# A change to a kernel

A Trainium2 kernel in Tile for eight cores. Each change is traced through the code before it is run; then its result is given, and at the end why.

## The inputs

From the reference program:

~~~python
D_MODEL = 1024
BATCH = 1
SEQ = 256
DEPTH = 2
GRID_W = 64
CTX_LEN = 256
N_HEADS = 8
Q_LORA = 256
KV_LORA = 128
QK_NOPE = 64
QK_ROPE = 32
V_HEAD = 64
ATT_WIDTH = N_HEADS * V_HEAD
ATT_SCALE = (QK_NOPE + QK_ROPE) ** -0.5
ROPE_BASE = 10000.0
Q_BLOCK = 128
FOURIER_WIDTH = 256
POOL_WINDOWS = (2, 4, 8, 16)
POOL_GROUP = 64
POOL_WIDTH = POOL_GROUP * len(POOL_WINDOWS)
N_BRANCH = 3
IN_WIDTH = Q_LORA + KV_LORA + QK_ROPE + FOURIER_WIDTH + POOL_WIDTH + N_BRANCH * D_MODEL
SPLITS = (Q_LORA, Q_LORA + KV_LORA, Q_LORA + KV_LORA + QK_ROPE,
          Q_LORA + KV_LORA + QK_ROPE + FOURIER_WIDTH,
          Q_LORA + KV_LORA + QK_ROPE + FOURIER_WIDTH + POOL_WIDTH)
PEER_HEADS = 8
N_KEYS = 128
N_EXPERTS = N_KEYS * N_KEYS
PEER_QDIM = 256
PEER_TOPK = 16
TOKEN_BLOCK = 128
EPS = 1e-6
kernel_name = "hybrid_mla_fnet_pool_peer_dit"
_drawn_inputs = setup_float32
def setup_float32(seed: int = 0) -> dict:
    key = jax.random.key(0)
    ks = jax.random.split(key, 25)
    D = D_MODEL
    def n(k, shape, s):
        return jax.random.normal(k, shape, jnp.float32) * s
    return {
        "x": n(ks[0], (BATCH, SEQ, D), 1.0),
        "c": n(ks[1], (BATCH, D), 1.0),
        "ctx": n(ks[2], (BATCH, CTX_LEN, D), 1.0),
        "c_ctx": n(ks[3], (D,), 1.0),
        "w_mod": n(ks[4], (DEPTH, D, 6 * D), 0.5 * D ** -0.5),
        "b_mod": n(ks[5], (DEPTH, 6 * D), 0.01),
        "norm1_g": 1.0 + n(ks[6], (DEPTH, D), 0.02),
        "norm2_g": 1.0 + n(ks[7], (DEPTH, D), 0.02),
        "w_in": n(ks[8], (DEPTH, D, IN_WIDTH), D ** -0.5),
        "b_gate": n(ks[9], (DEPTH, N_BRANCH * D), 0.01),
        "q_norm_g": 1.0 + n(ks[10], (DEPTH, Q_LORA), 0.02),
        "w_uq": n(ks[11], (DEPTH, Q_LORA, N_HEADS * (QK_NOPE + QK_ROPE)), Q_LORA ** -0.5),
        "kv_norm_g": 1.0 + n(ks[12], (DEPTH, KV_LORA), 0.02),
        "w_ukv": n(ks[13], (DEPTH, KV_LORA, N_HEADS * (QK_NOPE + V_HEAD)), KV_LORA ** -0.5),
        "w_oa": n(ks[14], (DEPTH, ATT_WIDTH, D), ATT_WIDTH ** -0.5),
        "w_ob": n(ks[15], (DEPTH, FOURIER_WIDTH, D), FOURIER_WIDTH ** -0.5),
        "w_grp": n(ks[16], (DEPTH, len(POOL_WINDOWS), POOL_GROUP, POOL_GROUP), POOL_GROUP ** -0.5),
        "pool_scale": 1.0 + n(ks[17], (DEPTH, POOL_WIDTH), 0.02),
        "w_oc": n(ks[18], (DEPTH, POOL_WIDTH, D), POOL_WIDTH ** -0.5),
        "w_out": n(ks[19], (DEPTH, D, D), D ** -0.5),
        "w_pq": n(ks[20], (DEPTH, D, PEER_HEADS * PEER_QDIM), D ** -0.5),
        "peer_keys": n(ks[21], (DEPTH, PEER_HEADS, 2, N_KEYS, PEER_QDIM // 2), (PEER_QDIM // 2) ** -0.5),
        "peer_down": n(ks[22], (DEPTH, N_EXPERTS, D), D ** -0.5),
        "peer_up": n(ks[23], (DEPTH, N_EXPERTS, D), PEER_HEADS ** -0.5),
        "final_g": 1.0 + n(ks[24], (D,), 0.02),
    }
def setup_float32(seed=0):
    import zlib
    import numpy as np
    out = dict(_drawn_inputs(seed))
    spreads = {}
    factors = {'ctx': 3.859,
     'b_mod': 3.771,
     'norm1_g': 6.151,
     'norm2_g': 34.944,
     'b_gate': 8.0,
     'q_norm_g': 8.0,
     'kv_norm_g': 8.0,
     'pool_scale': 8.0,
     'final_g': 8.174}
    for name, (base, spread) in spreads.items():
        noise = np.random.default_rng([zlib.crc32(name.encode()), seed]).standard_normal(out[name].shape)
        drawn = base * np.exp(spread * noise) if base else spread * noise
        out[name] = __import__('jax').numpy.asarray(drawn.astype(out[name].dtype))
    for name, factor in factors.items():
        out[name] = (out[name] * factor).astype(out[name].dtype)
    return out
def setup_inputs():
    return {k: jnp.asarray(v).astype(jnp.bfloat16) for k, v in setup_float32(0).items()}
~~~

## The kernel

This version passes the check below. Parts that the changes do not touch are left out, as marked.

~~~python
import math
import numpy as np
import ml_dtypes
import concourse.bass as bass
from concourse import mybir
F32 = mybir.dt.float32
BF = mybir.dt.bfloat16
U32 = mybir.dt.uint32
I32 = mybir.dt.int32
ALU = mybir.AluOpType
AF = mybir.ActivationFunctionType
AX = mybir.AxisListType
GROUPS = [list(range(8))]
EPS = 1e-6
SCALE = 96 ** -0.5
def input_shard_spec():
    a = ("core_a", "core_b", "hbm")
    return {
        "x": (None, a, None),
        "ctx": (None, a, None),
        "w_mod": (None, None, a),
        "b_mod": (None, a),
        "w_uq": (None, None, a),
        "w_ukv": (None, None, a),
        "peer_down": (None, a, None),
        "peer_up": (None, a, None),
    }
def _constants():
# ... lines 29 to 35 left out
    C, S = np.cos(ang) / 16, np.sin(ang) / 16
# ... lines 37 to 41 left out
    B = np.zeros((4, 256, 256))
# ... lines 43 to 77 left out
    c["iom"] = np.tile(np.arange(128)[None, :, None], (128, 1, 8)).astype(bf)
    c["io16"] = np.tile(np.arange(16)[None, :, None], (128, 1, 16)).astype(bf)
# ... lines 80 to 84 left out
    mk = np.zeros((128, 6))
# ... lines 86 to 90 left out
def kernel(tc, ins, outs):
    nc = tc.nc
    V, S, PE, GP, SY = nc.vector, nc.scalar, nc.tensor, nc.gpsimd, nc.sync
    pid = SY.partition_id()
    con = {k: nc.inline_tensor(v, name="kc_" + k) for k, v in _constants().items()}
    with (
        tc.tile_pool(name="cst", bufs=1) as cp,
        tc.tile_pool(name="main", bufs=1) as mp,
        tc.tile_pool(name="wk", bufs=2) as wk,
        tc.tile_pool(name="ps", bufs=8, space=bass.MemoryType.PSUM) as pp,
        tc.manual_schedule(engines={mybir.EngineType.DVE, mybir.EngineType.SP, mybir.EngineType.Activation, mybir.EngineType.PE}),
    ):
        def psum(dt=F32, shape=(128, 512)):
            return pp.tile(list(shape), dt, tag="ps", name="ps")
        def slot(tag, *shape, dt=BF):
            return mp.tile(list(shape), dt, tag="slot" + tag, name="slot" + tag)
        def exchange(out, in_, repeat=None, rearrange=None, sizes=None):
            with tc.collective(replica_groups=GROUPS, shared_outs=[out], sems=1) as cc:
                (sem,) = cc.sems
                kw = dict(repeat=repeat) if repeat else dict(rearrange=rearrange)
                inc = cc.remote_dma_broadcast_einops(out, in_, remote_sem=sem, sizes=sizes, **kw)
                cc.wait_inc(sem, inc, acquire=[out])
        def gather(out, in_):
            exchange(out, in_, repeat="R p f -> S p R f")
        def a2a(out, in_):
            exchange(out, in_, rearrange="R p S f -> S p R f")
        def warm(n):
            ps = psum()
            for i in range(n):
                PE.matmul(ps[:, :], lhsT=idb[:], rhs=ones[:].rearrange("p a b -> p (a b)").bitcast(BF)[:, 0:512], start=True, stop=True)
        scr = cp.tile([1, 64], F32, name="scr")
        nscr = [0]
        def after(ap):
            n = nscr[0] % 64
            nscr[0] += 1
            a = ap if ap.dtype == F32 else ap.bitcast(F32)
            SY.dma_start(out=scr[0:1, n:n + 1], in_=a)
        def load_wmod(l, ta, tb):
            s_ = ins["w_mod"][l].rearrange("(k p) c -> p k c", p=128)
            SY.dma_start(out=ta[:, :, 0:256], in_=s_[:, :, 0:256])
            SY.dma_start(out=ta[:, :, 256:512], in_=s_[:, :, 256:512])
            SY.dma_start(out=tb, in_=s_[:, :, 512:768])
            return [ta, tb]
        def k8(t, w_):
            return t.rearrange("p (k c) -> p k c", c=w_)
        vc = cp.tile([16, 128], BF, name="vc")
        vrow = [cp.tile([28, 128], BF, name="vrowa"), cp.tile([34, 128], BF, name="vrowb")]
        vrb = cp.tile([6, 128], BF, name="vrb")
        xin = slot("A", 64, 1024)
        idb = cp.tile([128, 128], BF, name="idb")
        SY.dma_start(out=xin[0:32, :], in_=ins["x"][0])
        SY.dma_start(out=xin[32:64, :], in_=ins["ctx"][0])
        S.dma_start(out=idb[:], in_=con["idb"][:, :])
        S.dma_start(out=vc[0:8, :], in_=ins["c"][0].rearrange("(a b) -> a b", b=128))
        S.dma_start(out=vc[8:16, :], in_=ins["c_ctx"][:].rearrange("(a b) -> a b", b=128))
# ... lines 146 to 156 left out
        def cap(name):
            h = con[name]
            return h[tuple(slice(None) for _ in h.shape)]
        def cload(name, shape, dt, src=None):
            t = cp.tile(shape, dt, name="k_" + name)
            SY.dma_start(out=t[:], in_=cap(name) if src is None else src)
            return t
        wts = {}
        def load_z(l):
            wzc = slot("C", 128, 8, 416)
            win = ins["w_in"][l].rearrange("(k p) c -> p k c", p=128)
            SY.dma_start(out=wzc[:], in_=win[:, :, 0:416])
            wuqb = wk.tile([128, 2, 128], BF, tag="wuq", name="wuq")
            SY.dma_start(out=wuqb[:, :, 0:96], in_=ins["w_uq"][l].rearrange("(r p) c -> p r c", p=128))
            wukv = wk.tile([128, 128], BF, tag="wukv", name="wukv")
            SY.dma_start(out=wukv[:], in_=ins["w_ukv"][l])
            wts.setdefault(l, {}).update(wzc=wzc, wuq=wuqb, wukv=wukv)
        def load_zf(l):
            wzf = slot("D", 128, 8, 512)
            SY.dma_start(out=wzf[:], in_=ins["w_in"][l].rearrange("(k p) c -> p k c", p=128)[:, :, 416:928])
            wts[l]["wzf"] = wzf
        def load_gate(l):
            t = slot("E", 128, 8, 3, 128)
            win = ins["w_in"][l].rearrange("(k p) c -> p k c", p=128)
            for b in range(3):
                SY.dma_start(out=t[:, :, b, :], in_=win[:, :, bass.ds(pid * 128 + 928 + 1024 * b, 128)])
            wts[l]["wg"] = t
        def load_oa(l):
            woa = slot("K", 128, 4, 1024)
            s_ = ins["w_oa"][l].rearrange("(r j p) d -> j r p d", r=8, j=4)
            for r in range(8):
                SY.dma_start(out=woa[16 * r:16 * r + 16], in_=ins["w_oa"][l][64 * r:64 * r + 64, :].rearrange("(j p) d -> p j d", p=16))
            wts[l]["woa"] = woa
        def load_obc(l):
            t = slot("L", 128, 2, 2, 1024)
            SY.dma_start(out=t[:, 0], in_=ins["w_ob"][l].rearrange("(k p) c -> p k c", p=128))
            SY.dma_start(out=t[:, 1], in_=ins["w_oc"][l].rearrange("(k p) c -> p k c", p=128))
            wts[l]["obc"] = t
        def load_out(l, c2):
            t = slot("MN"[c2], 128, 8, 512)
            SY.dma_start(out=t[:], in_=ins["w_out"][l].rearrange("(k p) c -> p k c", p=128)[:, :, c2 * 512:(c2 + 1) * 512])
            wts[l].setdefault("wo", []).append(t)
        def load_keys(l):
            t = slot("F", 128, 16, 128)
            SY.dma_start(out=t[:], in_=ins["peer_keys"][l].rearrange("h q k d -> k (h q) d"))
            wts[l]["keys"] = t
        def load_pq(l, c4):
            t = slot("CDBE"[c4], 128, 8, 512)
            SY.dma_start(out=t[:], in_=ins["w_pq"][l].rearrange("(k p) c -> p k c", p=128)[:, :, c4 * 512:(c4 + 1) * 512])
            wts[l].setdefault("pq", []).append(t)
        def load_down(l, q):
            t = slot("IJGH"[q], 128, 4, 1024)
            SY.dma_start(out=t[:], in_=ins["peer_down"][l].rearrange("(i p) d -> p i d", p=128)[:, 4 * q:4 * q + 4, :])
            wts[l].setdefault("down", []).append(t)
        def load_up(l, q):
            t = slot("KLMN"[q], 128, 16, 256)
            SY.dma_start(out=t[:], in_=ins["peer_up"][l].rearrange("(i p) d -> p i d", p=128)[:, :, 256 * q:256 * q + 256])
            wts[l].setdefault("up", []).append(t)
# ... lines 215 to 217 left out
        ones = cp.tile([128, 3, 128], F32, name="ones")
        for i, n_ in enumerate((1024, 256, 128)):
            V.memset(ones[:, i], 1.0 / n_)
        epst = cp.tile([128, 1], F32, name="epst")
        V.memset(epst[:], EPS)
        zc = cp.tile([128, 8, 32], F32, name="zc")
        V.memset(zc[:], 0.0)
        wgB = cp.tile([128, 2, 2, 128], BF, name="wgB")
# ... lines 226 to 228 left out
        vcT = cp.tile([128, 16], F32, name="vcT")
        V.tensor_copy(out=vcT[:], in_=pvc[:, :])
        th = cp.tile([128, 16], F32, name="th")
        S.activation(out=th[:], in_=vcT[:], func=AF.Tanh, scale=0.5)
        sil = cp.tile([128, 16], F32, name="sil")
        V.scalar_tensor_tensor(out=sil[:], in0=th[:], scalar=1.0, in1=vcT[:], op0=ALU.add, op1=ALU.mult)
        V.tensor_scalar(sil[:], sil[:], 0.5, None, op0=ALU.mult)
        cst = cp.tile([128, 8, 4], BF, name="cst")
        V.tensor_copy(out=cst[:, :, 0:2], in_=sil[:].rearrange("p (s k) -> p k s", s=2))
        V.tensor_tensor(out=cst[:, :, 2:4], in0=sil[:].rearrange("p (s k) -> p k s", s=2), in1=cst[:, :, 0:2], op=ALU.subtract)
        xT = cp.tile([128, 8, 64], F32, name="xT")
# ... lines 240 to 242 left out
        V.tensor_copy(out=xT[:], in_=px[:, :, :])
        def modulation(l, wm):
            pm = psum()
            pmv = pm[:, 0:24].rearrange("p (t s) -> p t s", s=4)
            for t in range(6):
                for k in range(8):
                    PE.matmul(pmv[:, t, :], lhsT=wm[t // 4][:, k, (t % 4) * 128:(t % 4 + 1) * 128], rhs=cst[:, k, :], start=(k == 0), stop=(k == 7))
            ms = cp.tile([128, 6, 4], F32, name="ms%d" % l)
            V.tensor_copy(out=ms[:], in_=pmv)
            mine = cp.tile([128, 6, 2], F32, name="mm%d" % l)
            V.tensor_tensor(out=mine[:], in0=ms[:, :, 0:2], in1=ms[:, :, 2:4], op=ALU.add)
            V.tensor_tensor(out=mine[:], in0=mine[:], in1=vT[:, 40 + 6 * l:46 + 6 * l].unsqueeze(2).to_broadcast([128, 6, 2]), op=ALU.add)
            allm = cp.tile([128, 8, 12], F32, name="am%d" % l)
            gather(allm[:], mine[:].rearrange("p t s -> p (t s)"))
            return allm
        def mod_views(l, allm):
            m = allm[:].rearrange("p r (t s) -> p (r t) s", s=2)
            gs = cp.tile([128, 2, 8, 2], F32, name="gs%d" % l)
            for w in range(2):
                V.scalar_tensor_tensor(
                    out=gs[:, w], in0=m[:, 24 * w + 8:24 * w + 16, :], scalar=1.0,
                    in1=vT[:, 16 * w + 8 * l:16 * w + 8 * l + 8].unsqueeze(2).to_broadcast([128, 8, 2]),
                    op0=ALU.add, op1=ALU.mult)
            return m, gs
        def rstd(ps):
            r = wk.tile([128, 128], F32, tag="rstd", name="rstd")
            n = ps.shape[-1]
            S.activation(out=r[:, 0:n], in_=ps, func=AF.Sqrt, bias=epst[:, 0:1])
            V.reciprocal(out=r[:, 0:n], in_=r[:, 0:n])
            return r[:, 0:n]
        def sumsq(ps, n):
            sq = wk.tile([128, 8, 64], F32, tag="f5", name="nsq", bufs=4)
            S.activation(out=sq[:, :, 0:n], in_=xT[:, :, 0:n], func=AF.Square)
            sr = wk.tile([128, 64], F32, tag="tsa", name="sr", bufs=1)
            V.tensor_reduce(out=sr[:, 0:n], in_=sq[:, :, 0:n].rearrange("p d t -> p t d"), axis=AX.X, op=ALU.add)
            PE.matmul(ps[:, 0:n], lhsT=ones[:, 0], rhs=sr[:, 0:n], start=True, stop=True)
        def bc4(ap, n, ns):
            return ap[:, :, 0:ns].unsqueeze(3).to_broadcast([128, n, ns, 32])
        def v4(ap):
            return ap.rearrange("p d (s t) -> p d s t", t=32)
        def scaled(src, nt, gs):
            ns = nt // 32
            t = wk.tile([128, 8, 64], F32, tag="f5", name="xg", bufs=4)
            V.tensor_tensor(out=v4(t[:, :, 0:nt]), in0=v4(src), in1=bc4(gs, 8, ns), op=ALU.mult)
            return t[:, :, 0:nt]
        def finish_h(t, r, gs, sh, nt, tag):
            ns = nt // 32
            hl = wk.tile([128, 2, 8, nt], BF, tag=tag, name="hl", bufs=1)
# ... lines 291 to 300 left out
        def hilo(dst_h, dst_l, src):
            S.activation(out=dst_h, in_=src, func=AF.Copy)
            V.tensor_tensor(out=dst_l, in0=src, in1=dst_h, op=ALU.subtract)
        ntr = [0, 0]
        def tr(n, split=False):
            for _ in range(n):
                i = ntr[l]
                ntr[l] += 1
                w_ = wts[l]["down"][i // 4][:, i % 4, :]
                ps = psum(BF, (128, 8, 128))
                for k in range(8):
                    PE.transpose(ps[:, k, :], w_[:, k * 128:(k + 1) * 128], idb[:])
                wv = w_.rearrange("p (k e) -> p k e", k=8)
                if split:
                    S.activation(out=wv[:, 0:4], in_=ps[:, 0:4, :], func=AF.Copy)
                    V.tensor_copy(out=wv[:, 4:8], in_=ps[:, 4:8, :])
                else:
                    S.activation(out=wv, in_=ps[:, :, :], func=AF.Copy)
        def derive(l):
# ... lines 320 to 325 left out
            wkr = wk.tile([128, 8, 2, 64], BF, tag="wkr", name="wkr", bufs=1)
# ... lines 327 to 336 left out
        xr = wk.tile([128, 8, 64], F32, tag="f5", name="xr", bufs=4)
        V.tensor_tensor(out=xr[:], in0=xT[:], in1=sd0.unsqueeze(1).to_broadcast([128, 8, 64]), op=ALU.mult)
        vT = cp.tile([128, 62], F32, name="vT")
        def load_vT(g):
            n = (28, 34)[g]
            pv = psum(BF, (128, n))
            PE.transpose(pv[:, :], vrow[g][:, :], idb[0:n, 0:n])
            for a, b, o in (((0, 16, 0), (16, 28, 40)), ((0, 24, 16), (24, 34, 52)))[g]:
                V.tensor_copy(out=vT[:, o:o + b - a], in_=pv[:, a:b])
# ... lines 346 to 359 left out
        for l in range(2):
            last = l == 1
            TX = 256 if last else 512
            NT = TX // 8
            ns = 1 if last else 2
            TH = NT // 2
            W = wts[l]
            m, gs = mods[l]
            if l == 0:
                hl = finish_h(xr[:], None, gs[:, 0], m[:, 0:8, :], 64, "hl")
            else:
                hl = finish_h(xg1, rstd(pssn[:, 0:64]), None, m[:, 0:8, :], 64, "hl")
            if l == 0:
                warm(9)
            else:
                tr(3, True)
            pz = psum()
            pzv = pz[:, 0:192].rearrange("p (c t) -> p c t", t=64)
            pk2 = psum()
            pkv_ = pk2[:, 0:128].rearrange("p (c t) -> p c t", t=64)
            for c3 in range(3):
                for hf in range(2):
                    for k in range(8):
                        PE.matmul(pzv[:, c3, :], lhsT=W["wzc"][:, k, c3 * 128:(c3 + 1) * 128], rhs=hl[:, hf, k, :], start=(k == 0 and hf == 0), stop=(k == 7 and hf == 1))
            for b in range(2):
                for hf in range(2):
                    for k in range(8):
                        PE.matmul(pkv_[64:128, b, :], lhsT=W["wkr"][:, k, b, :], rhs=hl[:, hf, k, :], start=(k == 0 and hf == 0), stop=(k == 7 and hf == 1))
            sqc = wk.tile([128, 3, 64], F32, tag="U", name="sqc", bufs=1)
# ... lines 389 to 393 left out
            cg = wk.tile([128, 3, 64], F32, tag="cg", name="cg", bufs=1)
            V.tensor_tensor(out=cg[:, 0:2], in0=pzv[:, 0:2], in1=vT[:, 52 + 2 * l:54 + 2 * l].unsqueeze(2).to_broadcast([128, 2, 64]), op=ALU.mult)
            V.tensor_scalar(cg[:, 2], pzv[:, 2], vT[:, 56 + l:57 + l], None, op0=ALU.mult)
            krt = wk.tile([128, 2, 64], F32, tag="krt", name="krt", bufs=1)
# ... lines 398 to 412 left out
            HT = []
# ... lines 414 to 429 left out
            zfp = wk.tile([64, 512], F32, tag="f5", name="zfp", bufs=4)
# ... lines 431 to 433 left out
            if l == 0:
                after(Zn[0:1, 0, 0:1])
                for l_ in range(2):
                    for g in range(4):
                        o = 64 * (g % 2)
                        SY.dma_start(out=wgB[o:o + 64, l_, g // 2, o:o + 64], in_=ins["w_grp"][l_][g])
                load_out(0, 0)
                load_out(0, 1)
            tgs = slot("PH"[ns - 1], 128, 8, 3, NT, dt=F32)
            hb = wk.tile([128, 3], F32, tag="hb", name="hb")
            if l == 0:
                pvb = psum(BF, (128, 6))
                PE.transpose(pvb[:, :], vrb[:, :], idb[0:6, 0:6])
                vTb = cp.tile([128, 6], F32, name="vTb")
                V.tensor_copy(out=vTb[:], in_=pvb[:, :])
            V.tensor_scalar(hb[:], vTb[:, 3 * l:3 * l + 3], 0.5, None, op0=ALU.mult)
            if l == 0:
                warm(6)
# ... lines 452 to 454 left out
            def gate(b, hf):
                if hf == 0:
                    gps[b] = psum()
                for k in range(8):
                    PE.matmul(gps[b][:, 0:TX], lhsT=W["wg"][:, k, b, :], rhs=HT[hf][:, :, k, :], start=(k == 0 and hf == 0), stop=(k == 7 and hf == 1))
                if hf == 1:
                    S.activation(out=tgs[:, :, b, :], in_=gps[b][:, 0:TX].rearrange("p (r t) -> p r t", t=NT), func=AF.Tanh, scale=0.5, bias=hb[:, b:b + 1])
            Zb = Zc[:].bitcast(BF)
            def lat(c, hf, s0, s1):
                v = Zb[:, 2 * c + hf].rearrange("p r (s t) -> p s r t", t=32)
                return v[:, s0:s1]
# ... lines 466 to 474 left out
            qT = mp.tile([128, 512], F32, tag="qT", name="qT")
            V.tensor_tensor(out=qT[:, 0:TX], in0=pq[:, 0:TX], in1=rq[:, 0:TX], op=ALU.mult)
            vTt = wk.tile([128, 512], F32, tag="f5", name="vTt", bufs=4)
            S.activation(out=vTt[64:128, :], in_=pkv[64:128, :], func=AF.Copy)
            nj = TX // 128
            st = wk.tile([128, 3, 4], F32, tag="sm", name="sm", bufs=1)
# ... lines 481 to 489 left out
            vhl = mp.tile([128, 2, 4, 64], BF, tag="vhl", name="vhl")
            pvv = pvt[:, 0:256].rearrange("p (j c) -> p j c", j=4)
            pT = mp.tile([128, 4, 4, 128], BF, tag="pT", name="pT")
            def soft_a(qt):
                w_ = 512 if qt < 2 else 256
                V.tensor_reduce(out=st[:, 0, qt:qt + 1], in_=scs[qt][:, 0:w_], axis=AX.X, op=ALU.max, negate=True)
                pe = wk.tile([128, 512], F32, tag="f5", name="pe", bufs=4)
                S.activation(out=pe[:, 0:w_], in_=scs[qt][:, 0:w_], func=AF.Exp, bias=st[:, 0, qt:qt + 1], accum_out=st[:, 1, qt:qt + 1])
                pes.append(pe)
            def soft_b(qt):
                w_ = 512 if qt < 2 else 256
                V.reciprocal(out=st[:, 2, qt:qt + 1], in_=st[:, 1, qt:qt + 1])
                pn = wk.tile([128, 512], BF, tag="pn", name="pn", bufs=2)
                V.tensor_scalar(pn[:, 0:w_], pes[qt][:, 0:w_], st[:, 2, qt:qt + 1], None, op0=ALU.mult)
                pns.append(pn)
            def soft_c(qt):
                ptr = psum(BF, (128, 4, 128))
                k0 = 0 if qt < 2 else 2
                for k in range(4 - k0):
                    PE.transpose(ptr[:, k, :], pns[qt][:, k * 128:(k + 1) * 128], idb[:])
                S.activation(out=pT[:, k0:4, qt, :], in_=ptr[:, 0:4 - k0, :], func=AF.Copy)
# ... lines 511 to 532 left out
            ah = wk.tile([64, 8, 2, NT], BF, tag="gy", name="ah", bufs=1)
            pav4 = pav[0:64, 0:TX].rearrange("p (s r t) -> p s r t", r=8, t=32)
            hilo(ah[:, :, 0, :].rearrange("p r (s t) -> p s r t", t=32), ah[:, :, 1, :].rearrange("p r (s t) -> p s r t", t=32), pav4)
            atR = mp.tile([128, 4, 2 * NT], BF, tag="atR", name="atR")
# ... lines 537 to 552 left out
            U = wk.tile([128, 2, ns, 64], F32, tag="U", name="U", bufs=1)
            S.activation(out=U[:], in_=pUv, func=AF.Copy)
            ph = wk.tile([128, 2, 2, NT], BF, tag="ph", name="ph", bufs=1)
# ... lines 556 to 558 left out
            def FG():
                for w2 in range(2):
                    for k in range(2):
                        for c_ in range(2):
                            PE.matmul(pF[:, w2 * NT:(w2 + 1) * NT], lhsT=cs[:, k, c_ * 256 + w2 * 128:c_ * 256 + w2 * 128 + 128], rhs=U[:, k, :, c_ * 32:c_ * 32 + 32], start=(k == 0 and c_ == 0), stop=(k == 1 and c_ == 1))
                for g in range(2):
                    for hf in range(2):
                        PE.matmul(pG[:, g * NT:(g + 1) * NT], lhsT=wgB[:, l, g, :], rhs=ph[:, g, hf, :], start=(hf == 0), stop=(hf == 1))
# ... lines 567 to 569 left out
            tg = mp.tile([128, 8, 3, NT], F32, tag="tg", name="tg")
            a2a(tg[:].rearrange("p r b t -> p r (b t)"), tgs[:].rearrange("p r b t -> p r (b t)"))
            after(tg[0:1, 0, 0, 0:1])
            if l == 0:
                load_keys(l)
                load_pq(l, 0)
                load_pq(l, 1)
            load_pq(l, 2)
            load_pq(l, 3)
            if l == 0:
                iom = cload("iom", [128, 128, 8], BF)
                io16 = cload("io16", [128, 16, 16], BF)
                ii = cload("ii", [128, 96], F32)
# ... lines 583 to 585 left out
            fh = wk.tile([128, 2, 2, NT], BF, tag="fh", name="fh", bufs=1)
            hilo(fh[:, :, 0], fh[:, :, 1], pF[:, 0:2 * NT].rearrange("p (g t) -> p g t", g=2))
            pgs_ = wk.tile([128, 2, NT], F32, tag="krt", name="pgs", bufs=1)
            V.tensor_tensor(out=pgs_[:], in0=pG[:, 0:2 * NT].rearrange("p (g t) -> p g t", g=2), in1=vT[:, 58 + 2 * l:60 + 2 * l].unsqueeze(2).to_broadcast([128, 2, NT]), op=ALU.mult)
            gh = wk.tile([128, 2, 2, NT], BF, tag="gh", name="gh", bufs=1)
            hilo(gh[:, :, 0], gh[:, :, 1], pgs_[:])
            def branch(which, src):
                p_ = psum()[:, 0:8 * NT].rearrange("p (d t) -> p d t", t=NT)
                for dt in range(8):
                    for k in range(2):
                        for hf in range(2):
                            PE.matmul(p_[:, dt, :], lhsT=W["obc"][:, which, k, dt * 128:(dt + 1) * 128], rhs=src[:, k, hf, :], start=(k == 0 and hf == 0), stop=(k == 1 and hf == 1))
                return p_
            g1 = wk.tile([128, 8, 64], F32, tag="f5", name="g1", bufs=4)[:, :, 0:NT]
            g2 = wk.tile([128, 8, 64], F32, tag="f5", name="g2", bufs=4)[:, :, 0:NT]
# ... lines 601 to 606 left out
            for c2 in range(2):
                pya = psum()[:, 0:4 * NT].rearrange("p (d t) -> p d t", t=NT)
                for d4 in range(4):
                    dt = 4 * c2 + d4
                    for j in range(4):
                        for hf in range(2):
                            PE.matmul(pya[:, d4, :], lhsT=W["woa"][:, j, dt * 128:(dt + 1) * 128], rhs=atR[:, j, hf * NT:(hf + 1) * NT], start=(j == 0 and hf == 0), stop=(j == 3 and hf == 1))
                pyas.append(pya)
            g3 = wk.tile([128, 8, 64], F32, tag="f5", name="g3", bufs=4)[:, :, 0:NT]
            gy = wk.tile([128, 8, 2, NT], BF, tag="gy", name="gy", bufs=1)
            for d in (slice(0, 4), slice(4, 8)):
                V.scalar_tensor_tensor(out=g3[:, d], in0=tg[:, d, 0], scalar=1.0, in1=pyas[d.start // 4], op0=ALU.add, op1=ALU.mult)
                V.tensor_tensor(out=g1[:, d], in0=g1[:, d], in1=g3[:, d], op=ALU.add)
                S.activation(out=gy[:, d, 0], in_=g1[:, d], func=AF.Copy, scale=0.5)
                V.scalar_tensor_tensor(out=gy[:, d, 1], in0=g1[:, d], scalar=0.5, in1=gy[:, d, 0], op0=ALU.mult, op1=ALU.subtract)
            S.activation(out=scr[0:1, 0:1], in_=epst[0:1, 0:1], func=AF.Sqrt)
            def add_gated(psrc, which, d, tmp):
                nd = d.stop - d.start
                V.tensor_tensor(out=v4(tmp), in0=v4(psrc), in1=m[:, which + d.start:which + d.stop, 0:ns].unsqueeze(3).to_broadcast([128, nd, ns, 32]), op=ALU.mult)
                V.tensor_tensor(out=xT[:, d, 0:NT], in0=xT[:, d, 0:NT], in1=tmp, op=ALU.add)
            nsq = wk.tile([128, 8, 64], F32, tag="nsq", name="nsq", bufs=1)
            nsr = wk.tile([128, 2, 64], F32, tag="krt", name="nsr", bufs=1)
            xg = wk.tile([128, 8, 64], F32, tag="f5", name="xg", bufs=4)[:, :, 0:NT]
# ... lines 630 to 636 left out
            for c2 in range(2):
                d = slice(4 * c2, 4 * c2 + 4)
                add_gated(pmxs[c2], 16, d, wk.tile([128, 8, 64], F32, tag="f5", name="nh2", bufs=4)[:, 0:4, 0:NT])
# ... lines 640 to 643 left out
            keysT = mp.tile([128, 16, 128], BF, tag="keysT", name="keysT")
            pkts = []
            for g in range(2):
# ... lines 647 to 649 left out
                pkts.append(pkt)
            hl2 = finish_h(xg, rstd(pss[:, 0:NT]), None, m[:, 24:32, :], NT, "hl")
            H2 = slot("A", 128, 8, 8, NT)
            gather(H2[:].rearrange("p r d t -> p r (d t)"), hl2[:, 0].rearrange("p d t -> p (d t)"))
# ... lines 654 to 656 left out
                    load_down(l, q)
            for g in range(2):
                S.activation(out=keysT[:, 8 * g:8 * g + 8, :], in_=pkts[g][:, :, :], func=AF.Copy)
            HH = 128 // NT
            ntile = 8 // HH
            qhl = mp.tile([128, 16, 2, NT], BF, tag="qhl", name="qhl")
            tsa = wk.tile([128, 4, 16], F32, tag="tsa", name="tsa", bufs=1)
            res = wk.tile([128, 4, 3, 16], F32, tag="res", name="res", bufs=1)
            def select(t0):
                tls = range(2)
                SC = [scs[t0 + i] for i in tls]
                sc2 = [wk.tile([128, 2, 128], F32, tag="sc2%d" % i, name="sc2", bufs=1) for i in tls]
                sv = wk.tile([128, 2, 2, 16], F32, tag="sv", name="sv")
                si = wk.tile([128, 2, 2, 16], U32, tag="si", name="si")
                pairs = [(i, p_) for p_ in range(2) for i in tls]
                for i, p_ in pairs:
                    V.max(out=sv[:, i, p_, 0:8], in_=SC[i][:, p_, :])
                yield
                for i, p_ in pairs:
                    V.match_replace(out=sc2[i][:, p_, :], in_to_replace=sv[:, i, p_, 0:8], in_values=SC[i][:, p_, :], imm_value=-3.0e38)
                for i, p_ in pairs:
                    V.max(out=sv[:, i, p_, 8:16], in_=sc2[i][:, p_, :])
                yield
                cand = [wk.tile([128, 16, 16], F32, tag="cand%d" % i, name="cand", bufs=1) for i in tls]
                for i in tls:
                    V.tensor_tensor(out=cand[i][:], in0=sv[:, i, 0, :].unsqueeze(2).to_broadcast([128, 16, 16]), in1=sv[:, i, 1, :].unsqueeze(1).to_broadcast([128, 16, 16]), op=ALU.add)
                yield
                for i, p_ in pairs:
                    V.max_index(si[:, i, p_, 0:8], sv[:, i, p_, 0:8], SC[i][:, p_, :])
                    V.max_index(si[:, i, p_, 8:16], sv[:, i, p_, 8:16], sc2[i][:, p_, :])
                yield
                sif = wk.tile([128, 2, 2, 16], BF, tag="sif", name="sif")
                V.tensor_copy(out=sif[:], in_=si[:])
                cf = [c_[:].rearrange("p a b -> p (a b)") for c_ in cand]
                cand2 = [sc2[i][:].rearrange("p a b -> p (a b)") for i in tls]
                po = wk.tile([128, 2, 2, 16], U32, tag="po", name="po")
                for i in tls:
                    V.max(out=tsa[:, t0 + i, 0:8], in_=cf[i])
                for i in tls:
                    V.match_replace(out=cand2[i], in_to_replace=tsa[:, t0 + i, 0:8], in_values=cf[i], imm_value=-3.0e38)
                for i in tls:
                    V.max_index(po[:, i, 0, 0:8], tsa[:, t0 + i, 0:8], cf[i])
                for i in tls:
                    V.max(out=tsa[:, t0 + i, 8:16], in_=cand2[i])
                for i in tls:
                    V.max_index(po[:, i, 0, 8:16], tsa[:, t0 + i, 8:16], cand2[i])
                V.tensor_scalar(po[:, :, 1, :], po[:, :, 0, :], 15, None, op0=ALU.bitwise_and)
                V.tensor_scalar(po[:, :, 0, :], po[:, :, 0, :], 4, None, op0=ALU.logical_shift_right)
                pof = wk.tile([128, 2, 2, 16], BF, tag="pof", name="pof")
                V.tensor_copy(out=pof[:], in_=po[:])
                eq = wk.tile([128, 2, 2, 16, 16], BF, tag="gy", name="eq", bufs=1)
                e4 = eq[:].rearrange("p i q a k -> p (i q) a k")
                for i in tls:
                    V.tensor_tensor(out=e4[:, 2 * i:2 * i + 2], in0=io16[:].unsqueeze(1).to_broadcast([128, 2, 16, 16]), in1=pof[:, i].unsqueeze(2).to_broadcast([128, 2, 16, 16]), op=ALU.is_equal)
                for i in tls:
                    V.tensor_tensor(out=e4[:, 2 * i:2 * i + 2], in0=e4[:, 2 * i:2 * i + 2], in1=sif[:, i].unsqueeze(3).to_broadcast([128, 2, 16, 16]), op=ALU.mult)
                for i in tls:
                    V.tensor_reduce(out=res[:, t0 + i, 0:2, :], in_=eq[:, i].rearrange("p q a k -> p q k a"), axis=AX.X, op=ALU.add)
            def run(gen, n=99):
                for _ in range(n):
                    if next(gen, 0) == 0:
                        break
            scs = []
            def scores(tl):
                ps = psum()
                for hh in range(HH):
                    for p_ in range(2):
                        c16 = (tl * HH + hh) * 2 + p_
                        for hf in range(2):
                            PE.matmul(ps[hh * NT:(hh + 1) * NT, p_ * 128:(p_ + 1) * 128], lhsT=qhl[:, c16, hf, :], rhs=keysT[:, c16, :], start=(hf == 0), stop=(hf == 1),
                                      tile_position=(0, hh * NT))
                sc = wk.tile([128, 2, 128], F32, tag="sc", name="sc", bufs=4)
                S.activation(out=sc[:], in_=ps[:, 0:256].rearrange("p (a b) -> p a b", a=2), func=AF.Copy)
                scs.append(sc)
            gen = None
            for c4 in range(4):
                pv_ = psum()[:, 0:256].rearrange("p (c t) -> p c t", t=64)
                for c in range(4):
                    for hf in range(ns):
                        for k in range(8):
                            rhs = hl2[:, hf, k, :] if ns == 2 else hl2[:, :, k, :]
                            PE.matmul(pv_[:, c, :], lhsT=W["pq"][c4][:, k, c * 128:(c + 1) * 128], rhs=rhs, start=(k == 0 and hf == 0), stop=(k == 7 and hf == ns - 1))
                if ns == 1:
                    qf = wk.tile([128, 4, 32], F32, tag="cg", name="qf", bufs=1)
                    S.activation(out=qf[:], in_=pv_[:, :, 32:64], func=AF.Copy)
                    V.tensor_tensor(out=qf[:], in0=pv_[:, :, 0:32], in1=qf[:], op=ALU.add)
                    pv_ = qf[:]
                if gen:
                    run(gen, 2)
                hilo(qhl[:, 4 * c4:4 * c4 + 4, 0, :], qhl[:, 4 * c4:4 * c4 + 4, 1, :], pv_)
                if HH == 2 and c4 >= 1:
                    scores(c4 - 1)
                if HH == 2 and c4 == 2:
                    gen = select(0)
                    run(gen, 1)
                if HH == 4 and c4 == 2:
                    scores(0)
            if l == 0:
                wm1 = load_wmod(1, slot("C", 128, 8, 512)[:], slot("D", 128, 8, 256)[:])
            for q in range(4):
                load_up(l, q)
            if last:
                act1 = slot("O", 128, 2, 16, 128)
            act = [act1[:, h] if last else slot("OP"[h], 128, 16, 256) for h in range(2)]
            def down_mm(i):
                ps = psum()
                for k in range(8):
                    PE.matmul(ps[:, 0:TX], lhsT=W["down"][i // 4][:, i % 4, k * 128:(k + 1) * 128], rhs=H2[:, :, k, :], start=(k == 0), stop=(k == 7))
                pr = ps[:, 0:TX].rearrange("p (r h t) -> p h r t", h=2, t=TH)
                for h in range(2):
                    S.activation(out=act[h][:, i, :].rearrange("p (r t) -> p r t", t=TH), in_=pr[:, h], func=AF.Gelu_apprx_tanh)
            tr(max(0, 2 - ntr[l]))
            scores(ntile - 1)
            if gen is None:
                gen = select(0)
            loop = iter(range(16))
            done = []
            def down(n):
                for _ in range(n):
                    i = next(loop)
                    done.append(i)
                    tr(max(0, min(16, i + 3) - ntr[l]))
                    down_mm(i)
            down(4)
            run(gen)
            if l == 0:
                allm1 = modulation(1, wm1)
            down(5 if l == 0 else 7)
            if l == 0:
                run(select(2))
            P3 = psum()
            P3v = P3[:, 0:3 * NT].rearrange("p (q t) -> p q t", t=NT)
            mk = mask[:, 0:2] if HH == 2 else mask[:, 2:6]
            fold = ii[:, 0:64] if HH == 2 else ii[:, 64:96]
            M = HH * 16
            r3 = wk.tile([128, 3, NT], BF, tag="r3", name="r3", bufs=1)
            def folded(q0, q1):
                n = q1 - q0
                for tl in range(ntile):
                    xp = wk.tile([128, 3, HH, 16], F32, tag="xp", name="xp")
                    V.tensor_tensor(out=xp[:, q0:q1], in0=res[:, tl, q0:q1].unsqueeze(2).to_broadcast([128, n, HH, 16]), in1=mk.unsqueeze(1).unsqueeze(3).to_broadcast([128, n, HH, 16]), op=ALU.mult)
                    for q_ in range(q0, q1):
                        PE.matmul(P3v[tl * M:(tl + 1) * M, q_, :], lhsT=xp[:, q_].rearrange("p h k -> p (h k)"), rhs=fold, start=True, stop=True, tile_position=(0, tl * M))
                V.tensor_copy(out=r3[:, q0:q1], in_=P3v[:, q0:q1])
            ex = wk.tile([128, 4, 16], F32, tag="ex", name="ex", bufs=1)
            exs = wk.tile([128, 2, 4], F32, tag="exs", name="exs", bufs=1)
            V.tensor_tensor(out=ex[:, 0:ntile], in0=tsa[:, 0:ntile], in1=tsa[:, 0:ntile, 0:1].to_broadcast([128, ntile, 16]), op=ALU.subtract)
            S.activation(out=ex[:, 0:ntile], in_=ex[:, 0:ntile], func=AF.Exp)
            folded(0, 2)
            down(1)
            def gates_of_chosen():
                V.tensor_reduce(out=exs[:, 0, 0:ntile], in_=ex[:, 0:ntile], axis=AX.X, op=ALU.add)
                V.reciprocal(out=exs[:, 1, 0:ntile], in_=exs[:, 0, 0:ntile])
                V.tensor_tensor(out=res[:, 0:ntile, 2, :], in0=ex[:, 0:ntile], in1=exs[:, 1, 0:ntile].unsqueeze(2).to_broadcast([128, ntile, 16]), op=ALU.mult)
                folded(2, 3)
            Gr = []
            ab = [slot("BF"[i], 128, 2, 2, 128, 8) for i in range(2)]
            for h in range(2):
                Gs = slot("CD"[h], 128, 8, 16, TH)
                for c in range(TH // 8):
                    ch = TH // 8 * h + c
                    A = ab[ch // 2 % 2][:, ch % 2, 0]
                    B = ab[ch // 2 % 2][:, ch % 2, 1]
                    down(ch % 2 if l == 0 else 1)
                    tsl = slice(ch * 8, ch * 8 + 8)
                    V.tensor_tensor(out=B, in0=iom[:], in1=r3[:, 1, tsl].unsqueeze(1).to_broadcast([128, 128, 8]), op=ALU.is_equal)
                    V.tensor_tensor(out=A, in0=iom[:], in1=r3[:, 0, tsl].unsqueeze(1).to_broadcast([128, 128, 8]), op=ALU.is_equal)
                    if ch == 0:
                        gates_of_chosen()
                    V.tensor_tensor(out=A, in0=A, in1=r3[:, 2, tsl].unsqueeze(1).to_broadcast([128, 128, 8]), op=ALU.mult)
                    for g in range(2):
                        ps = psum()
                        pv_ = ps[:, :].rearrange("p (t i) -> p t i", t=4)
                        for t4 in range(4):
                            t = g * 4 + t4
                            PE.matmul(pv_[:, t4, :], lhsT=B[:, :, t], rhs=A[:, :, t], start=True, stop=True)
                        S.activation(out=Gs[:].rearrange("p s i t -> p (s i) t")[:, :, c * 8 + g * 4:c * 8 + g * 4 + 4], in_=pv_.rearrange("p t i -> p i t"), func=AF.Copy)
                gr = slot("EF"[h], 128, 8, 16, TH)
                a2a(gr[:].rearrange("p s i t -> p s (i t)"), Gs[:].rearrange("p s i t -> p s (i t)"))
# ... lines 836 to 843 left out
            nsq = wk.tile([128, 8, 64], F32, tag="nsq", name="nsq", bufs=1)
            nsr = wk.tile([128, 64], F32, tag="tsa", name="nsr", bufs=1)
            pssn = psum()
            xg1 = wk.tile([128, 8, 64], F32, tag="f5", name="xg1", bufs=4)[:, :, 0:NT]
            def collect(q):
# ... lines 849 to 852 left out
                add_gated(ps[:, 0:2 * NT].rearrange("p (d t) -> p d t", t=NT), 40, d, wk.tile([128, 2, 64], F32, tag="krt", name="nh3", bufs=1)[:, :, 0:NT])
# ... lines 854 to 864 left out
            def up_mm(q, h):
                for dt in (2 * q, 2 * q + 1):
                    ps = psum()
                    for i in range(16):
                        PE.matmul(ps[:, 0:8 * TH], lhsT=W["up"][q][:, i, (dt % 2) * 128:(dt % 2 + 1) * 128], rhs=act[h][:, i, :], start=(i == 0), stop=(i == 15))
                    src = ps[:, 0:8 * TH].rearrange("p (s t) -> p s t", t=TH)
                    if dt % 2:
                        V.tensor_copy(out=pout[:, q, :, dt % 2, TH * h:TH * h + TH], in_=src)
                    else:
                        S.activation(out=pout[:, q, :, dt % 2, TH * h:TH * h + TH], in_=src, func=AF.Copy)
            def mult(h):
                for i4 in range(4):
                    a3 = act[h][:, 4 * i4:4 * i4 + 4, :].rearrange("p i (r t) -> p r i t", t=TH)
                    for r2 in range(2):
                        V.tensor_tensor(out=a3[:, 4 * r2:4 * r2 + 4], in0=a3[:, 4 * r2:4 * r2 + 4], in1=Gr[h][:, 4 * r2:4 * r2 + 4, 4 * i4:4 * i4 + 4, :], op=ALU.mult)
# ... lines 880 to 898 left out
            for q in range(4):
# ... lines 900 to 903 left out
                if l == 0:
# ... lines 905 to 910 left out
                        load_obc(1)
                    elif q == 2:
                        load_down(1, 3)
                        load_out(1, 0)
                    else:
                        load_out(1, 1)
                        load_keys(1)
                if q > 0:
# ... lines 919 to 921 left out
        y = wk.tile([128, 8, 32], BF, tag="gy", name="yfin", bufs=1)
        V.tensor_tensor(out=y[:], in0=xg1, in1=r.unsqueeze(1).to_broadcast([128, 8, 32]), op=ALU.mult)
        ps = psum()
        for q in range(4):
# ... lines 926 to 928 left out
        V.tensor_copy(out=yo[:], in_=ps[:, 0:256])
# ... lines 930 to 934 left out
~~~

## The check

Each version is built for the chip and then run in the instruction-level simulator with its race detector on. The run must end, and the outputs must be finite and agree with the reference within bounds. A version can fail by a data race, a semaphore race, a deadlock, NaN or inf, wrong values, a read of memory that it has not written, or a refusal by the build. The simulator fills memory that was never written with NaN and refuses most reads of bytes that still belong to an earlier tile. Tile gives a tile its slot at its first write; tiles of one tag take their slots in the order in which the code first writes them, while other ready work may be reordered; a deadlock over slots is found when the kernel is built. The race detector takes semaphore waits and drains, with what follows from them, as order. Queue order serves between TensorE's matmuls and transposes, except in the row-tile case below; on another engine it does not order a compute instruction's write after an earlier compute instruction's read, whatever the distance. It also counts as data races, when nothing orders them, two engines on one PSUM bank and 32-partition quadrant, reads included; two matmuls from different row tiles of one tiling mode into one bank and quadrant; and two Pool instructions in which different Q7 cores both read or both write the same 16 partitions, the cores being counted from each operand's start partition. A wait on an engine's compute instruction covers its earlier compute instructions. Most reads of SBUF or PSUM bytes last written under another tensor's name are refused, padding included.

## Change 1, to the kernel above

~~~diff
--- before.py
+++ after.py
@@ -372,7 +372,7 @@
             if l == 0:
                 warm(9)
             else:
-                tr(3, True)
+                tr(4, True)
             pz = psum()
             pzv = pz[:, 0:192].rearrange("p (c t) -> p c t", t=64)
             pk2 = psum()
@@ -438,7 +438,6 @@
                         o = 64 * (g % 2)
                         SY.dma_start(out=wgB[o:o + 64, l_, g // 2, o:o + 64], in_=ins["w_grp"][l_][g])
                 load_out(0, 0)
-                load_out(0, 1)
             tgs = slot("PH"[ns - 1], 128, 8, 3, NT, dt=F32)
             hb = wk.tile([128, 3], F32, tag="hb", name="hb")
             if l == 0:
@@ -571,6 +570,7 @@
             a2a(tg[:].rearrange("p r b t -> p r (b t)"), tgs[:].rearrange("p r b t -> p r (b t)"))
             after(tg[0:1, 0, 0, 0:1])
             if l == 0:
+                load_out(0, 1)
                 load_keys(l)
                 load_pq(l, 0)
                 load_pq(l, 1)
@@ -612,6 +612,10 @@
                         for hf in range(2):
                             PE.matmul(pya[:, d4, :], lhsT=W["woa"][:, j, dt * 128:(dt + 1) * 128], rhs=atR[:, j, hf * NT:(hf + 1) * NT], start=(j == 0 and hf == 0), stop=(j == 3 and hf == 1))
                 pyas.append(pya)
+            if l == 0:
+                warm(4)
+            else:
+                tr(2)
             g3 = wk.tile([128, 8, 64], F32, tag="f5", name="g3", bufs=4)[:, :, 0:NT]
             gy = wk.tile([128, 8, 2, NT], BF, tag="gy", name="gy", bufs=1)
             for d in (slice(0, 4), slice(4, 8)):
@@ -657,26 +661,29 @@
                     load_down(l, q)
             for g in range(2):
                 S.activation(out=keysT[:, 8 * g:8 * g + 8, :], in_=pkts[g][:, :, :], func=AF.Copy)
+            if l == 1:
+                tr(2, True)
             HH = 128 // NT
             ntile = 8 // HH
             qhl = mp.tile([128, 16, 2, NT], BF, tag="qhl", name="qhl")
             tsa = wk.tile([128, 4, 16], F32, tag="tsa", name="tsa", bufs=1)
             res = wk.tile([128, 4, 3, 16], F32, tag="res", name="res", bufs=1)
-            def select(t0):
+            def select(t0, chosen=None, gates=None):
                 tls = range(2)
-                SC = [scs[t0 + i] for i in tls]
                 sc2 = [wk.tile([128, 2, 128], F32, tag="sc2%d" % i, name="sc2", bufs=1) for i in tls]
                 sv = wk.tile([128, 2, 2, 16], F32, tag="sv", name="sv")
                 si = wk.tile([128, 2, 2, 16], U32, tag="si", name="si")
                 pairs = [(i, p_) for p_ in range(2) for i in tls]
-                for i, p_ in pairs:
-                    V.max(out=sv[:, i, p_, 0:8], in_=SC[i][:, p_, :])
-                yield
-                for i, p_ in pairs:
-                    V.match_replace(out=sc2[i][:, p_, :], in_to_replace=sv[:, i, p_, 0:8], in_values=SC[i][:, p_, :], imm_value=-3.0e38)
-                for i, p_ in pairs:
-                    V.max(out=sv[:, i, p_, 8:16], in_=sc2[i][:, p_, :])
-                yield
+                SC = []
+                for i in tls:
+                    SC.append(scs[t0 + i])
+                    for p_ in range(2):
+                        V.max(out=sv[:, i, p_, 0:8], in_=SC[i][:, p_, :])
+                    for p_ in range(2):
+                        V.match_replace(out=sc2[i][:, p_, :], in_to_replace=sv[:, i, p_, 0:8], in_values=SC[i][:, p_, :], imm_value=-3.0e38)
+                    for p_ in range(2):
+                        V.max(out=sv[:, i, p_, 8:16], in_=sc2[i][:, p_, :])
+                    yield
                 cand = [wk.tile([128, 16, 16], F32, tag="cand%d" % i, name="cand", bufs=1) for i in tls]
                 for i in tls:
                     V.tensor_tensor(out=cand[i][:], in0=sv[:, i, 0, :].unsqueeze(2).to_broadcast([128, 16, 16]), in1=sv[:, i, 1, :].unsqueeze(1).to_broadcast([128, 16, 16]), op=ALU.add)
@@ -698,6 +705,8 @@
                     V.max_index(po[:, i, 0, 0:8], tsa[:, t0 + i, 0:8], cf[i])
                 for i in tls:
                     V.max(out=tsa[:, t0 + i, 8:16], in_=cand2[i])
+                if chosen:
+                    chosen()
                 for i in tls:
                     V.max_index(po[:, i, 0, 8:16], tsa[:, t0 + i, 8:16], cand2[i])
                 V.tensor_scalar(po[:, :, 1, :], po[:, :, 0, :], 15, None, op0=ALU.bitwise_and)
@@ -705,6 +714,8 @@
                 pof = wk.tile([128, 2, 2, 16], BF, tag="pof", name="pof")
                 V.tensor_copy(out=pof[:], in_=po[:])
                 eq = wk.tile([128, 2, 2, 16, 16], BF, tag="gy", name="eq", bufs=1)
+                if gates:
+                    gates()
                 e4 = eq[:].rearrange("p i q a k -> p (i q) a k")
                 for i in tls:
                     V.tensor_tensor(out=e4[:, 2 * i:2 * i + 2], in0=io16[:].unsqueeze(1).to_broadcast([128, 2, 16, 16]), in1=pof[:, i].unsqueeze(2).to_broadcast([128, 2, 16, 16]), op=ALU.is_equal)
@@ -712,6 +723,15 @@
                     V.tensor_tensor(out=e4[:, 2 * i:2 * i + 2], in0=e4[:, 2 * i:2 * i + 2], in1=sif[:, i].unsqueeze(3).to_broadcast([128, 2, 16, 16]), op=ALU.mult)
                 for i in tls:
                     V.tensor_reduce(out=res[:, t0 + i, 0:2, :], in_=eq[:, i].rearrange("p q a k -> p q k a"), axis=AX.X, op=ALU.add)
+            ex = wk.tile([128, 4, 16], F32, tag="ex", name="ex", bufs=1)
+            exs = wk.tile([128, 2, 4], F32, tag="exs", name="exs", bufs=1)
+            def chosen():
+                V.tensor_tensor(out=ex[:, 0:ntile], in0=tsa[:, 0:ntile], in1=tsa[:, 0:ntile, 0:1].to_broadcast([128, ntile, 16]), op=ALU.subtract)
+                S.activation(out=ex[:, 0:ntile], in_=ex[:, 0:ntile], func=AF.Exp)
+            def gates_of_chosen():
+                V.tensor_reduce(out=exs[:, 0, 0:ntile], in_=ex[:, 0:ntile], axis=AX.X, op=ALU.add)
+                V.reciprocal(out=exs[:, 1, 0:ntile], in_=exs[:, 0, 0:ntile])
+                V.tensor_tensor(out=res[:, 0:ntile, 2, :], in0=ex[:, 0:ntile], in1=exs[:, 1, 0:ntile].unsqueeze(2).to_broadcast([128, ntile, 16]), op=ALU.mult)
             def run(gen, n=99):
                 for _ in range(n):
                     if next(gen, 0) == 0:
@@ -741,9 +761,11 @@
                     S.activation(out=qf[:], in_=pv_[:, :, 32:64], func=AF.Copy)
                     V.tensor_tensor(out=qf[:], in0=pv_[:, :, 0:32], in1=qf[:], op=ALU.add)
                     pv_ = qf[:]
-                if gen:
+                if gen and HH == 2:
                     run(gen, 2)
                 hilo(qhl[:, 4 * c4:4 * c4 + 4, 0, :], qhl[:, 4 * c4:4 * c4 + 4, 1, :], pv_)
+                if gen and HH == 4:
+                    run(gen, 1)
                 if HH == 2 and c4 >= 1:
                     scores(c4 - 1)
                 if HH == 2 and c4 == 2:
@@ -751,6 +773,7 @@
                     run(gen, 1)
                 if HH == 4 and c4 == 2:
                     scores(0)
+                    gen = select(0, chosen, gates_of_chosen)
             if l == 0:
                 wm1 = load_wmod(1, slot("C", 128, 8, 512)[:], slot("D", 128, 8, 256)[:])
             for q in range(4):
@@ -767,8 +790,6 @@
                     S.activation(out=act[h][:, i, :].rearrange("p (r t) -> p r t", t=TH), in_=pr[:, h], func=AF.Gelu_apprx_tanh)
             tr(max(0, 2 - ntr[l]))
             scores(ntile - 1)
-            if gen is None:
-                gen = select(0)
             loop = iter(range(16))
             done = []
             def down(n):
@@ -783,32 +804,22 @@
                 allm1 = modulation(1, wm1)
             down(5 if l == 0 else 7)
             if l == 0:
-                run(select(2))
+                run(select(2, chosen, gates_of_chosen))
             P3 = psum()
             P3v = P3[:, 0:3 * NT].rearrange("p (q t) -> p q t", t=NT)
             mk = mask[:, 0:2] if HH == 2 else mask[:, 2:6]
             fold = ii[:, 0:64] if HH == 2 else ii[:, 64:96]
             M = HH * 16
             r3 = wk.tile([128, 3, NT], BF, tag="r3", name="r3", bufs=1)
-            def folded(q0, q1):
-                n = q1 - q0
+            def folded():
                 for tl in range(ntile):
                     xp = wk.tile([128, 3, HH, 16], F32, tag="xp", name="xp")
-                    V.tensor_tensor(out=xp[:, q0:q1], in0=res[:, tl, q0:q1].unsqueeze(2).to_broadcast([128, n, HH, 16]), in1=mk.unsqueeze(1).unsqueeze(3).to_broadcast([128, n, HH, 16]), op=ALU.mult)
-                    for q_ in range(q0, q1):
+                    V.tensor_tensor(out=xp[:], in0=res[:, tl].unsqueeze(2).to_broadcast([128, 3, HH, 16]), in1=mk.unsqueeze(1).unsqueeze(3).to_broadcast([128, 3, HH, 16]), op=ALU.mult)
+                    for q_ in range(3):
                         PE.matmul(P3v[tl * M:(tl + 1) * M, q_, :], lhsT=xp[:, q_].rearrange("p h k -> p (h k)"), rhs=fold, start=True, stop=True, tile_position=(0, tl * M))
-                V.tensor_copy(out=r3[:, q0:q1], in_=P3v[:, q0:q1])
-            ex = wk.tile([128, 4, 16], F32, tag="ex", name="ex", bufs=1)
-            exs = wk.tile([128, 2, 4], F32, tag="exs", name="exs", bufs=1)
-            V.tensor_tensor(out=ex[:, 0:ntile], in0=tsa[:, 0:ntile], in1=tsa[:, 0:ntile, 0:1].to_broadcast([128, ntile, 16]), op=ALU.subtract)
-            S.activation(out=ex[:, 0:ntile], in_=ex[:, 0:ntile], func=AF.Exp)
-            folded(0, 2)
+                V.tensor_copy(out=r3[:], in_=P3v)
             down(1)
-            def gates_of_chosen():
-                V.tensor_reduce(out=exs[:, 0, 0:ntile], in_=ex[:, 0:ntile], axis=AX.X, op=ALU.add)
-                V.reciprocal(out=exs[:, 1, 0:ntile], in_=exs[:, 0, 0:ntile])
-                V.tensor_tensor(out=res[:, 0:ntile, 2, :], in0=ex[:, 0:ntile], in1=exs[:, 1, 0:ntile].unsqueeze(2).to_broadcast([128, ntile, 16]), op=ALU.mult)
-                folded(2, 3)
+            folded()
             Gr = []
             ab = [slot("BF"[i], 128, 2, 2, 128, 8) for i in range(2)]
             for h in range(2):
@@ -819,10 +830,8 @@
                     B = ab[ch // 2 % 2][:, ch % 2, 1]
                     down(ch % 2 if l == 0 else 1)
                     tsl = slice(ch * 8, ch * 8 + 8)
-                    V.tensor_tensor(out=B, in0=iom[:], in1=r3[:, 1, tsl].unsqueeze(1).to_broadcast([128, 128, 8]), op=ALU.is_equal)
+                    (GP if l == 1 else V).tensor_tensor(out=B, in0=iom[:], in1=r3[:, 1, tsl].unsqueeze(1).to_broadcast([128, 128, 8]), op=ALU.is_equal)
                     V.tensor_tensor(out=A, in0=iom[:], in1=r3[:, 0, tsl].unsqueeze(1).to_broadcast([128, 128, 8]), op=ALU.is_equal)
-                    if ch == 0:
-                        gates_of_chosen()
                     V.tensor_tensor(out=A, in0=A, in1=r3[:, 2, tsl].unsqueeze(1).to_broadcast([128, 128, 8]), op=ALU.mult)
                     for g in range(2):
                         ps = psum()
@@ -911,8 +920,8 @@
                         load_obc(1)
                     elif q == 2:
                         load_down(1, 3)
+                    else:
                         load_out(1, 0)
-                    else:
                         load_out(1, 1)
                         load_keys(1)
                 if q > 0:
~~~

### Trace

1. Hunks in diff order.
 - `tr(4, True)`: one more in-place transpose of a down tile in layer 1, tag "ps".
 - `load_out(0, 1)` moves on the SP queue from before `tgs` to after `after(tg[0:1, 0, 0, 0:1])`; slot N.
 - After the `pya` loop: `warm(4)` (layer 0) or `tr(2)` (layer 1); one or two "ps" tiles.
 - After `keysT`: `tr(2, True)` in layer 1.
 - `select` takes `chosen` and `gates`, reads `scs` lazily, and goes per score tile instead of per step.
 - `chosen()` after the second `V.max` on the candidates; `gates()` before the first write of `eq`.
 - `ex`, `exs`, `chosen`, `gates_of_chosen` move before the query loop.
 - The query loop advances `gen` differently for HH 2 and HH 4; layer 1 creates `gen` at c4 == 2.
 - `folded()` does three quantities at once, after `down(1)`.
 - B is compared on GP in layer 1.
 - `load_out(1, 0)` moves from q == 2 to the last `else`; slot M.

2. Transposes. Does `tr` touch unloaded or out-of-list tiles? With only the printed calls, layer 1 takes i = 0..3 (`down[0]`), then 4, 5 and 6, 7 (`down[1]`). Afterwards `tr(max(0, 2 - ntr[l]))` is `tr(0)`, and `down` calls `tr(max(0, min(16, i + 3) - ntr[l]))`: zero for i = 0..5, one at i = 6 (9 - 8), up to 16 at i = 13. Each tile is transposed once, before its `down_mm(i)`. `load_down(1, 3)` is issued in layer 0, and the list needs q order, so quarters 0 to 2 precede it; the lines that load them, and any further `tr` calls, are left out. Nothing printed makes the index exceed 15.

3. Can a split transpose race? `ps` is [128, 8, 128] bf16, 2 KiB, one bank; ACT reads 0:4 and DVE 4:8. Both readers sit in one tile, and same-bank accesses by two engines within one tensor are serialized by the dependency tracking. The writes to `wv` wait for the PE reads of `w_`, which Tile tracks as write-after-read. This closes.

4. Could the inserted PE work lock up over eight PSUM slots? At `tr(2)` the printed live tiles are the two `pyas`, read by DVE just afterwards; the branch results precede them. Two transpose tiles are evacuated by ACT with no dependence on the `g3` operations. `warm(4)` takes one tile that nobody reads, 512 fp32 columns, all `start=True`, reading `idb` and `ones` written long before. At `tr(2, True)` the `pkts` tiles have their ACT readers directly ahead, and DVE's half depends on PE and on ACT's half, traced before it. No later operation is needed to free an earlier one.

5. Weight loads. Does `load_out(0, 1)` arrive before its reader? It still appends second to "wo", after `load_out(0, 0)`, and precedes the left-out output products that fill `pmxs`. It waits behind the `after` DMA for `tg`, which depends on gates and the a2a, not on `w_out`. `load_out(1, 0)` goes to the branch that follows q == 2, still before `load_out(1, 1)`, so the list order holds. Slot M held `up` quarter 2, and a later load only gives it more time. No cycle appears.

6. `select` in layer 0 (NT 64, HH 2, ntile 4). c4 = 1: `scores(0)`. c4 = 2: `scores(1)`, `gen = select(0)`, `run(gen, 1)` handles i = 0. c4 = 3: `run(gen, 2)` handles i = 1, then `cand`. `scs[0]` and `scs[1]` exist. After `down(4)`, `run(gen)` finishes. `run` stops only on the default 0; a yield gives None, so the count is right. `select(2, ...)` starts after `scores(2)` and `scores(3)`.

7. Layer 1 (NT 32, HH 4, ntile 2). `scores(0)` reads c16 = 0..7, produced by c4 = 0, 1; it is called at c4 = 2. `gen` is created there; at c4 = 3 `run(gen, 1)` touches only `scs[0]`. `scores(1)` follows the loop, and the resumed generator then does `SC.append(scs[1])`. The lazy append is what avoids an index error. The inner order max, match_replace, max is kept for both halves of each tile.

8. Are `tsa` and `res` complete when `chosen` and `gates` read and write? In layer 0 `select(0)` has written `tsa[:, 0:2]` and `select(2)` has just written 2:4, both halves, before `chosen()`. In layer 1 both tiles are written at that place. `ex` is then written 0:ntile, exponentiated in place on ACT, and summed by DVE. `gates` writes `res[:, 0:ntile, 2, :]`; `res[..., 0:2, :]` is written by the reductions. All of it precedes `folded()`.

9. Does the ACT/DVE exchange inside `select` form a cycle? DVE's `tensor_reduce` waits for ACT's Exp; ACT waits for DVE's subtraction and, ahead of it, Gelu and transpose copies of the `down` calls before it. Those need PE and the H2 gather, not a DVE instruction behind `gates`; `tr` in `down` is unsplit. In layer 0 `modulation(1, wm1)` is wholly before `select(2)`. `eq` in tag "gy" with one buffer gets its slot at its first write, after `gates`, and its predecessor's reads do not depend on `gates`. No cycle.

10. `folded`: `xp[:]` is [128, 3, HH, 16], fully written; `res[:, tl].unsqueeze(2)` and the mask broadcast to it. Layer 0 outputs four column tiles of 32 partitions, layer 1 two of 64; both cover 128. All row positions are 0, so these are not different row tiles. Every matmul has `start=True` with one contribution, so clearing `has_written` elsewhere in the bank harms nothing, since the Trainium skill (PSUM) says that bits, not data, are cleared. `r3[:]` then copies only written columns: 3 * NT.

11. GP write of B. Legal memory? `iom`, `r3` and `ab` are all SBUF; no PSUM operand reaches Pool. Values 0..127 are exact in bf16. The Trainium skill does not list which compare operations GpSimd takes in `tensor_tensor`; that stays a small risk for the build. Start partitions are all 0 with 128 partitions, so core k keeps its own 16 partitions in every Pool operation of this kind.

12. Ordering for B. In layer 1 TH is 16, so ch runs 0, 1, 2, 3: `ab[0]` halves 0, 1, then `ab[1]` halves 0, 1. No half is rewritten. DVE writes A at index 0, GP writes B at index 1: disjoint bytes. The matmul `lhsT=B[:, :, t]` waits on GP through Tile's semaphores, as does GP on DVE's `r3`. Slots B and F were `pq[2]` and `keys`; the first write, now from GP, waits for their PE readers. Pool is not in the `manual_schedule` set, so it may reorder, but only ready work.

13. Can Pool's B and the collectives block one another? If the h = 0 a2a sits in Pool's queue before B of ch 2, it needs `Gs` of h = 0 from every core, which does not need ch 2. `gr` for h = 1 takes slot F after the `ab[1]` readers, and its source needs those matmuls anyway. No circular wait. DVE may block on the shared port with GpSimd, which costs time only.

14. Weighing. No printed line gives an unwritten read, unordered access, wrong index or cycle. The riskiest new access is the GP write of B beside DVE's write of A; it closes by `ab[ch // 2 % 2][:, ch % 2, 1]` being disjoint from index 0 and by tracked dependencies into `lhsT=B[:, :, t]`. Remaining doubts are GpSimd's acceptance of `is_equal` and left-out `tr` calls. The forecast is that it passes.

Verdict before the run: it passes the check (chance of passing: 80 in 100).

### Result

The version was refused by the build.

~~~text
AssertionError: tensor_tensor on nc.gpsimd: is_equal with in0 dt.bfloat16, in1 dt.bfloat16 and out dt.bfloat16 has no Pool-engine datapath: with a floating-point out the Pool engine runs only pow, or add, subtract and mult on floating-point inputs (neuron-cc: NCC_IBIR766 "the Pool engine only supports pow/add/subtract/mult for float TensorTensor", or NCC_IXCG966 / NCC_IXCG083 when in0 is a 32- or 64-bit integer); use nc.vector.tensor_tensor
~~~

## Trying a fix

Step 11 raised this doubt about the layer 1 write of `B`: `is_equal` with bf16 `iom`, `r3` and `out` has no Pool datapath. The build's list for floats holds `mult`, so Pool can take the product of `A` instead, while `B` returns to `V`. No other printed GP operation compares.

~~~diff
--- before.py
+++ after.py
@@ -831,7 +831,7 @@
                     down(ch % 2 if l == 0 else 1)
                     tsl = slice(ch * 8, ch * 8 + 8)
-                    (GP if l == 1 else V).tensor_tensor(out=B, in0=iom[:], in1=r3[:, 1, tsl].unsqueeze(1).to_broadcast([128, 128, 8]), op=ALU.is_equal)
+                    V.tensor_tensor(out=B, in0=iom[:], in1=r3[:, 1, tsl].unsqueeze(1).to_broadcast([128, 128, 8]), op=ALU.is_equal)
                     V.tensor_tensor(out=A, in0=iom[:], in1=r3[:, 0, tsl].unsqueeze(1).to_broadcast([128, 128, 8]), op=ALU.is_equal)
-                    V.tensor_tensor(out=A, in0=A, in1=r3[:, 2, tsl].unsqueeze(1).to_broadcast([128, 128, 8]), op=ALU.mult)
+                    (GP if l == 1 else V).tensor_tensor(out=A, in0=A, in1=r3[:, 2, tsl].unsqueeze(1).to_broadcast([128, 128, 8]), op=ALU.mult)
                     for g in range(2):
                         ps = psum()
~~~

`mult` with three bf16 operands in SBUF is in the message's Pool list, and both compares stay on DVE. Pool waits for DVE's `A`, and the matmuls wait for Pool's product, by tracked dependencies. All operands start at partition 0, so each core keeps its partitions, and a 0 or 1 times a bf16 gate is exact. No tile or slot is added. The remaining risk is a second fault elsewhere in the change that the refusal hid. Chance of passing: 84 in 100.

The patched version passed the check.

The run confirms that the build accepts `mult` on bf16 on Pool and that the rest of the change passes with it; the patched version was not run on a chip. The patch cures the fault. It gives up the compare of `B` on Pool, which did not depend on `A`: Pool's product now has to wait for DVE's compare of `A`. No run tested any other hunk alone.

## Why change 1 failed

The rule comes from the message: in a `tensor_tensor` with a floating-point out, Pool runs pow, or add, subtract and mult on floating-point inputs. It binds the operation and the dtypes together, wherever the operands lie. Before the change the compare ran on `V` in both layers, so the rule was never met. With the change, layer 0 still takes `V`, and the line trips it when `l == 1`.

On a chip. The build refuses this version, so no program exists and nothing reaches a chip.

The trace in hindsight. Step 11 stood at the faulty line. It checked SBUF placement, the exactness of 0..127 and the partitions of each core, named the choice of operation as a doubt, and left it as "a small risk for the build". Step 14 listed the doubt again and still forecast a pass. The printed code shows what the rule applies to: `iom`, `r3` and `ab` are bf16 and the op is `ALU.is_equal`. The exact list of legal operations comes from the message. The Trainium skill's GPSIMD page takes a `TENSOR_TENSOR` add as its example, and an add supports no conclusion about a compare.

The ordering argument of step 12 for B on Pool was not tested: the failing version was never built, and in the patched version DVE writes B. The patched version's pass bears on the like case of A, which Pool now writes in layer 1 and the matmuls read.

To carry over. When an elementwise instruction moves from VectorE to the Pool engine, check the ALU operation together with the dtypes of inputs and output, besides memory and partitions: in a `tensor_tensor` with a floating-point out only pow, or add, subtract and mult on floating-point inputs, is accepted.
